# A change to a kernel

A Trainium2 kernel in Tile for eight cores. Each change is traced through the code before it is run; then its result is given, and at the end why.

## The inputs

From the reference program:

~~~python
D_MODEL = 1024
BATCH = 1
SEQ = 1024
DEPTH = 1
N_META = 16
HEAD_DIM = 64
ATTN_HEADS = (D_MODEL // 2) // HEAD_DIM
KV_HEADS = 2
GQA_GROUP = ATTN_HEADS // KV_HEADS
ATTN_WIDTH = ATTN_HEADS * HEAD_DIM
KV_WIDTH = KV_HEADS * HEAD_DIM
LRU_WIDTH = D_MODEL // 2
LRU_BLOCKS = 8
LRU_BLOCK = LRU_WIDTH // LRU_BLOCKS
LRU_C = 8.0
CONV_WIDTH = 4
WINDOW = 128
BLOCK = 128
PAD = BLOCK - N_META
MIX_WIDTH = ATTN_WIDTH + LRU_WIDTH
IN_WIDTH = ATTN_WIDTH + 2 * KV_WIDTH + 2 * LRU_WIDTH
D_FF = 4 * D_MODEL
EPS = 1e-6
NEG = -1e30
kernel_name = "hymba_griffin_swa_sink_hybrid"
_drawn_inputs = setup_float32
def setup_float32(seed: int = 0) -> dict:
    key = jax.random.key(0)
    ks = jax.random.split(key, 20)
    f32 = jnp.float32
    def nrm(k, shape, scale):
        return jax.random.normal(k, shape, f32) * scale
    u = jax.random.uniform(ks[10], (DEPTH, LRU_WIDTH), f32, 0.9, 0.999)
    a0 = u ** (1.0 / LRU_C)
    lru_lambda = jnp.log(a0) - jnp.log1p(-a0)
    return {
        "x": nrm(ks[0], (BATCH, SEQ, D_MODEL), 1.0),
        "meta_tokens": nrm(ks[1], (N_META, D_MODEL), 1.0),
        "g_pre_mix": 1.0 + nrm(ks[2], (DEPTH, D_MODEL), 0.05),
        "w_in": nrm(ks[3], (DEPTH, D_MODEL, IN_WIDTH), D_MODEL ** -0.5),
        "conv_w": nrm(ks[4], (DEPTH, CONV_WIDTH, LRU_WIDTH), CONV_WIDTH ** -0.5),
        "conv_b": nrm(ks[5], (DEPTH, LRU_WIDTH), 0.01),
        "w_a": nrm(ks[6], (DEPTH, LRU_BLOCKS, LRU_BLOCK, LRU_BLOCK), LRU_BLOCK ** -0.5),
        "b_a": nrm(ks[7], (DEPTH, LRU_WIDTH), 0.01),
        "w_x": nrm(ks[8], (DEPTH, LRU_BLOCKS, LRU_BLOCK, LRU_BLOCK), LRU_BLOCK ** -0.5),
        "b_x": nrm(ks[9], (DEPTH, LRU_WIDTH), 0.01),
        "lru_lambda": lru_lambda,
        "attn_sinks": nrm(ks[11], (DEPTH, ATTN_HEADS), 0.5),
        "w_out": nrm(ks[12], (DEPTH, MIX_WIDTH, D_MODEL), MIX_WIDTH ** -0.5),
        "g_post_mix": 1.0 + nrm(ks[13], (DEPTH, D_MODEL), 0.05),
        "g_pre_ffn": 1.0 + nrm(ks[14], (DEPTH, D_MODEL), 0.05),
        "w_ff1": nrm(ks[15], (DEPTH, D_MODEL, D_FF), D_MODEL ** -0.5),
        "w_ff2": nrm(ks[16], (DEPTH, D_FF, D_MODEL), D_FF ** -0.5),
        "g_post_ffn": 1.0 + nrm(ks[17], (DEPTH, D_MODEL), 0.05),
    }
def setup_float32(seed=0):
    import zlib
    import numpy as np
    out = dict(_drawn_inputs(seed))
    spreads = {}
    factors = {'b_a': 33.567, 'b_x': 25.66, 'attn_sinks': 8.0}
    for name, (base, spread) in spreads.items():
        noise = np.random.default_rng([zlib.crc32(name.encode()), seed]).standard_normal(out[name].shape)
        drawn = base * np.exp(spread * noise) if base else spread * noise
        out[name] = __import__('jax').numpy.asarray(drawn.astype(out[name].dtype))
    for name, factor in factors.items():
        out[name] = (out[name] * factor).astype(out[name].dtype)
    return out
def setup_inputs():
    return {k: jnp.asarray(v).astype(jnp.bfloat16) for k, v in setup_float32(0).items()}
~~~

## The kernel

This version passes the check below. Lines that stand in the diff are not repeated here, as marked.

~~~python
import concourse.bass as bass
import concourse.tile as tile
from concourse import mybir
from concourse.libnrt import (
    CoreAddress,
    get_dma_mask_from_physical,
    logical_to_physical_core_id,
)
from concourse.masks import make_identity
BF = mybir.dt.bfloat16
F32 = mybir.dt.float32
ACT = mybir.ActivationFunctionType
OP = mybir.AluOpType
AX = mybir.AxisListType
POOL = mybir.EngineType.Pool
SP = mybir.EngineType.SP
N_ARMS = 512
GROUP = [list(range(8))]
NEG = -1e30
EPS = 1e-6
def input_shard_spec():
    return {
        "conv_w": (None, None, "hbm"),
        "conv_b": (None, "hbm"),
        "w_a": (None, "hbm", None, None),
        "b_a": (None, "hbm"),
        "w_x": (None, "hbm", None, None),
        "b_x": (None, "hbm"),
        "lru_lambda": (None, "hbm"),
        "attn_sinks": (None, "hbm"),
        "w_ff1": (None, None, "hbm"),
        "w_ff2": (None, "hbm", None),
    }
def _route(arm, r):
    base = arm.logical - arm.logical % 8
    me = logical_to_physical_core_id(arm.logical, arm.node_id_4)
    to = logical_to_physical_core_id(base + r, arm.node_id_4)
    c = CoreAddress.from_physical(to)
    return dict(
        pid=c.pnc,
        routing_id=c.rid,
        dma_engine_mask=get_dma_mask_from_physical(me, to),
    )
def _n_engines(arm, src, dst):
    base = arm.logical - arm.logical % 8
    s = logical_to_physical_core_id(base + src, arm.node_id_4)
    d = logical_to_physical_core_id(base + dst, arm.node_id_4)
    return bin(get_dma_mask_from_physical(s, d)).count("1")
def kernel(tc, ins, outs):
    nc = tc.nc
    with (
        tc.sbuf_pool(name="const", bufs=1) as const,
        tc.sbuf_pool(name="work", bufs=2) as work,
        tc.psum_pool(name="psum", bufs=1) as psum,
    ):
        _body(tc, nc, ins, outs, const, work, psum)
def _body(tc, nc, ins, outs, const, work, psum):
    out = outs[0][0]
    x_in = ins["x"][0]
    w_in = ins["w_in"][0].rearrange("(k p) c -> p k c", p=128)
    w_out = ins["w_out"][0]
    def ps(name):
        return psum.tile([128, 512], F32, name=name, tag="g", bufs=3)
# ... lines 64 to 71 stand in the diff
    w_xr = const.tile([128, 8, 256], BF, name="w_xr")
    w_yr = const.tile([128, 8, 256], BF, name="w_yr")
    w_q = const.tile([128, 8, 256], BF, name="w_q")
    w_k = const.tile([128, 8, 128], BF, name="w_k")
    w_v = const.tile([128, 8, 64], BF, name="w_v")
    wo = const.tile([128, 4, 1024], BF, name="wo")
    ff1 = [const.tile([128, 8, 512], BF, name=f"ff1_{i}") for i in range(4)]
    ff2 = [const.tile([128, 4, 1024], BF, name=f"ff2_{i}") for i in range(4)]
# ... lines 80 to 133 stand in the diff
    gom = const.tile([128, 1024], BF, name="gom")
    gof = const.tile([128, 1024], BF, name="gof")
# ... lines 136 to 147 stand in the diff
            ld2(out=dst[i * 64 : i * 64 + 64, :, i * 64 : i * 64 + 64], in_=blocks[i])
# ... lines 149 to 243 stand in the diff
                for k in range(8):
                    nc.tensor.matmul(
                        zxv[:, t, :], w_xr[:, k, t * 128 : t * 128 + 128], ut[:, k, 109:256],
                        start=k == 0, stop=k == 7,
                    )
            xr = work.tile([128, 2, 147], BF, name=f"xr_{n}", tag="xr")
            nc.scalar.copy(xr[:], zxv)
            zc = ps(f"zc_{n}")
            zcv = zc[:, 0:288].rearrange("p (t c) -> p t c", t=2)
            for t in range(2):
                for j in range(4):
                    nc.tensor.matmul(
                        zcv[:, t, :], diag[:, t, j, :], xr[:, t, j : j + 144], start=j == 0, stop=j == 3
                    )
            xc = work.tile([128, 2, 144], BF, name=f"xc_{n}", tag="xc")
            for t in range(2):
                nc.vector.tensor_scalar(
                    out=xc[:, t, :], in0=zcv[:, t, :], scalar1=cbf[:, t : t + 1], scalar2=None, op0=OP.add
                )
            th = []
            for what, wb, bias in (("r", wab, ba), ("i", wxb, bx)):
                zg = ps(f"zg{what}_{n}")
                zgv = zg[:, 0:288].rearrange("p (t c) -> p t c", t=2)
                for t in range(2):
                    nc.tensor.matmul(zgv[:, t, :], wb[:, t, :], xc[:, t, :], start=True, stop=False)
                    nc.tensor.matmul(
                        zgv[:, t, :], bias[0:1, t * 128 : t * 128 + 128], ones[:], start=False, stop=True
                    )
                tt = work.tile([128, 2, 144], F32, name=f"th{what}_{n}", tag=f"th{what}", bufs=1)
                nc.scalar.activation(tt[:], zgv, ACT.Tanh, scale=0.5)
                th.append(tt)
            thr, thi = th
            ylog = work.tile([128, 2, 144], F32, name=f"ylog_{n}", tag="ylog", bufs=1)
            for t in range(2):
                nc.vector.tensor_scalar(
                    out=ylog[:, t, :], in0=thr[:, t, :], scalar1=1.0, scalar2=c4[:, t : t + 1],
                    op0=OP.add, op1=OP.mult,
                )
            tn = work.tile([128, 2, 144], F32, name=f"tn_{n}", tag="tn", bufs=1)
            nc.scalar.activation(tn[:], ylog[:], ACT.Tanh, scale=0.5)
            a = work.tile([128, 2, 144], F32, name=f"a_{n}", tag="a")
            nc.scalar.activation(a[:], ylog[:], ACT.Exp)
            ex = work.tile([128, 2, 2], F32, name=f"ex_{n}", tag="ex")
            ysum = work.tile([128, 2], F32, name=f"ysum_{n}", tag="ysum")
            nc.vector.tensor_reduce(out=ysum[:], in_=ylog[:, :, 0:128], axis=AX.X, op=OP.add)
            nc.scalar.activation(ex[:, :, 0], ysum[:], ACT.Exp)
            root = work.tile([128, 2, 144], F32, name=f"root_{n}", tag="root", bufs=1)
            nc.scalar.activation(root[:], tn[:], ACT.Sqrt, scale=-1.0)
            ic = work.tile([128, 2, 144], F32, name=f"ic_{n}", tag="ic", bufs=1)
            nc.vector.scalar_tensor_tensor(
                out=ic[:], in0=thi[:], scalar=1.0, in1=xc[:], op0=OP.add, op1=OP.mult
            )
            a1 = work.tile([128, 2, 144], F32, name=f"a1_{n}", tag="a1", bufs=1)
            nc.vector.scalar_tensor_tensor(
                out=a1[:], in0=a[:], scalar=1.0, in1=ic[:], op0=OP.add, op1=OP.mult
            )
            u = work.tile([128, 2, 144], F32, name=f"u_{n}", tag="u")
# ... lines 301 to 310 stand in the diff
                ag[w][:], ex[:].rearrange("p t e -> p (t e)"), remote_sem=s_ag[w], repeat="R p f -> S p R f"
            )
            cc.wait_inc(s_ag[w], inc, acquire=[ag[w][:]])
            def fold(keep, skip, init, name):
                av = ag[w][:, :, 0:4:2]
                hv = ag[w][:, :, 1:4:2]
                kb = keep[:].unsqueeze(2).to_broadcast([128, 8, 2])
                sb = skip[:].unsqueeze(2).to_broadcast([128, 8, 2])
                am = work.tile([128, 8, 2], F32, name=f"am_{name}", tag="am")
                hm = work.tile([128, 8, 2], F32, name=f"hm_{name}", tag="hm")
                nc.vector.tensor_tensor(out=am[:], in0=av, in1=kb, op=OP.mult)
                nc.vector.tensor_tensor(out=hm[:], in0=hv, in1=kb, op=OP.mult)
                nc.vector.tensor_tensor(out=am[:], in0=am[:], in1=sb, op=OP.add)
                st = work.tile([128, 2, 8], F32, name=f"st_{name}", tag=f"st_{name}", bufs=1)
                for t in range(2):
                    nc.vector.tensor_tensor_scan(
                        st[:, t, :], am[:, :, t], hm[:, :, t],
# ... lines 328 to 334 stand in the diff
                for k in range(8):
                    nc.tensor.matmul(
# ... lines 337 to 360 stand in the diff
                nc.tensor.matmul(zk[:, 0:256], w_k[:, k, :], ut[:, k, :], start=k == 0, stop=k == 7)
            kt = work.tile([128, 256], BF, name=f"kt_{n}", tag="kt")
            nc.scalar.copy(kt[:], zk[:, 0:256])
            zv = ps(f"zv_{n}")
            for b in range(2):
                for k in range(8):
                    nc.tensor.matmul(
                        zv[:, b * 64 : b * 64 + 64], ut[:, k, b * 128 : b * 128 + 128], w_v[:, k, :],
                        start=k == 0, stop=k == 7,
                    )
            v = work.tile([128, 2, 64], BF, name=f"v_{n}", tag="v")
            nc.scalar.copy(v[:], zv[:, 0:128].rearrange("p (b d) -> p b d", b=2))
            zq = ps(f"zq_{n}")
            for t in range(2):
                for k in range(8):
                    nc.tensor.matmul(
                        zq[:, t * 128 : t * 128 + 128], w_q[:, k, t * 128 : t * 128 + 128],
                        ut[:, k, 128:256], start=k == 0, stop=k == 7,
                    )
            qt = work.tile([128, 2, 128], BF, name=f"qt_{n}", tag="qt")
            nc.scalar.copy(qt[:], zq[:, 0:256].rearrange("p (t c) -> p t c", t=2))
            rm = work.tile([128, 4], F32, name=f"rm_{n}", tag="rm")
            sc = []
            for i in range(2):
                s = ps(f"s{i}_{n}")
                rows = slice(i * 64, i * 64 + 64)
                for j in range(2):
                    o = s[:, j * 256 : j * 256 + 256]
                    nc.tensor.matmul(o, qt[rows, j, :], kt[rows, :], start=True, stop=False)
                    nc.tensor.matmul(o, ident[:], mask[w][:], start=False, stop=True)
                nc.vector.tensor_reduce(
                    out=rm[:, 2 * i : 2 * i + 2], in_=s[:].rearrange("p (j c) -> p j c", j=2),
                    axis=AX.X, op=OP.max,
                )
                sc.append(s)
            m = work.tile([128, 4], F32, name=f"m_{n}", tag="m")
            nc.vector.scalar_tensor_tensor(
                out=m[:], in0=rm[:], scalar=0.125, in1=sinkf[:], op0=OP.mult, op1=OP.max
            )
            nm = work.tile([128, 4], F32, name=f"nm_{n}", tag="nm")
            nc.vector.tensor_scalar(out=nm[:], in0=m[:], scalar1=-1.0, scalar2=None, op0=OP.mult)
            sm = work.tile([128, 4], F32, name=f"sm_{n}", tag="sm")
            nc.vector.tensor_tensor(out=sm[:], in0=sinkf[:], in1=nm[:], op=OP.add)
            es = work.tile([128, 4], F32, name=f"es_{n}", tag="es")
            nc.scalar.activation(es[:], sm[:], ACT.Exp)
            den = work.tile([128, 4], F32, name=f"den_{n}", tag="den")
            pr = work.tile([128, 4, 256], BF, name=f"pr_{n}", tag="pr", bufs=1)
            for h in range(4):
                nc.scalar.activation(
                    pr[:, h, :], sc[h // 2][:, h % 2 * 256 : h % 2 * 256 + 256], ACT.Exp,
                    bias=nm[:, h : h + 1], scale=0.125, accum_out=den[:, h : h + 1],
                )
            nc.vector.tensor_tensor(out=den[:], in0=den[:], in1=es[:], op=OP.add)
            rd = work.tile([128, 4], F32, name=f"rd_{n}", tag="rd")
            nc.vector.reciprocal(out=rd[:], in_=den[:])
            for h in range(4):
                nc.vector.tensor_scalar(
                    out=pr[:, h, :], in0=pr[:, h, :], scalar1=rd[:, h : h + 1], scalar2=None, op0=OP.mult
                )
            pp = psum.tile([128, 8, 128], BF, name=f"pp_{n}", tag="g", bufs=3)
            for h in range(4):
                for b in range(2):
                    nc.tensor.transpose(pp[:, 2 * h + b, :], pr[:, h, b * 128 : b * 128 + 128], ident[:])
            pt = work.tile([128, 8, 128], BF, name=f"ptr_{n}", tag="ptr", bufs=1)
            nc.vector.tensor_copy(pt[:, 0:4, :], pp[:, 0:4, :])
            nc.scalar.copy(pt[:, 4:8, :], pp[:, 4:8, :])
            zo = ps(f"zo_{n}")
            zov = zo[:, 0:256].rearrange("p (j c) -> p j c", j=2)
            for h in range(4):
                i, j = h // 2, h % 2
                for b in range(2):
                    nc.tensor.matmul(
                        zov[i * 64 : i * 64 + 64, j, :], v[:, b, :], pt[:, 2 * h + b, :],
                        start=b == 0, stop=b == 1,
# ... lines 435 to 474 stand in the diff
            )
            r2s[w] = r2
            if w == 0:
                carry[0] = fold(mates, nmates, None, "all")
        def ffn(w):
            n = f"w{w}"
            act = const.tile([128, 16, 128], BF, name=f"act_{n}")
            for i in range(4):
                z = psum.tile([128, 4, 128], F32, name=f"zf{i}_{n}", tag="ff1", bufs=2)
                for j in range(4):
                    for k in range(8):
                        nc.tensor.matmul(
                            z[:, j, :], ff1[i][:, k, j * 128 : j * 128 + 128], h2t[w][:, k, :],
                            start=k == 0, stop=k == 7,
                        )
                rl = work.tile([128, 4, 128], F32, name=f"rl{i}_{n}", tag="rl")
                nc.scalar.activation(rl[:], z[:], ACT.Relu)
# ... lines 492 to 498 stand in the diff
                    nc.tensor.matmul(
# ... lines 500 to 523 stand in the diff
                if r_ == 0:
                    nc.sync.dma_start(out=out[w * 512 : w * 512 + 128, :], in_=fin[:])
                    total = sum(_n_engines(arm, s, 0) for s in range(2, 8))
                    cc.wait_inc(s_out[w], total, acquire=[orx[w][:]])
                    nc.sync.dma_start(
                        out=out[w * 512 + 128 : w * 512 + 512, :].rearrange("(g p) d -> p g d", p=128),
                        in_=orx[w][:],
                    )
                elif g:
                    rows = slice(p * 64, p * 64 + 64)
                    cc.remote_dma(
                        orx[w][rows, g - 1, :], fin[rows, :], remote_sem=s_out[w], **_route(arm, 0)
                    )
        mixer(0)
        mixer(1)
        ffn(0)
        ffn(1)
~~~

## The check

Each version is built for the chip and then run in the instruction-level simulator with its race detector on. The run must end, and the outputs must be finite and agree with the reference within bounds. A version can fail by a data race, a semaphore race, a deadlock, NaN or inf, wrong values, a read of memory that it has not written, or a refusal by the build. The simulator fills memory that was never written with NaN and refuses most reads of bytes that still belong to an earlier tile. Tile gives a tile its slot at its first write; tiles of one tag take their slots in the order in which the code first writes them, while other ready work may be reordered; a deadlock over slots is found when the kernel is built.

## Change 1, to the kernel above

~~~diff
--- before.py
+++ after.py
@@ -64,8 +64,8 @@
     def acc(name):
         return psum.tile([128, 512], F32, name=name, tag="acc", bufs=3)
     ag = [const.tile([128, 8, 4], F32, name=f"ag{w}") for w in range(2)]
-    mrx = [const.tile([128, 1024], BF, name=f"mrx{w}") for w in range(2)]
-    frx = [const.tile([128, 1024], BF, name=f"frx{w}") for w in range(2)]
+    mrx = [[const.tile([128, 512], BF, name=f"mrx{w}{d}") for d in range(2)] for w in range(2)]
+    frx = [[const.tile([128, 512], BF, name=f"frx{w}{d}") for d in range(2)] for w in range(2)]
     orx = [const.tile([128, 3, 1024], BF, name=f"orx{w}") for w in range(2)]
     xo = [const.tile([128, 1024], BF, name=f"xo{w}") for w in range(2)]
     xh = [const.tile([128, 1024], BF, name=f"xh{w}") for w in range(2)]
@@ -80,54 +80,11 @@
     mask = [const.tile([128, 256], BF, name=f"mask{w}") for w in range(2)]
     before = const.tile([128, 8], F32, name="before")
     mates = const.tile([128, 8], F32, name="mates")
-    nc.gpsimd.memset(before[:], 0.0)
-    nc.gpsimd.memset(mates[:], 0.0)
-    for w in range(2):
-        nc.gpsimd.memset(mask[w][:], 0.0)
-        nc.gpsimd.affine_select(
-            out=mask[w][:, 0:128], in_=mask[w][:, 0:128], compare_op=OP.is_gt,
-            fill=NEG, base=0, pattern=[[1, 128]], channel_multiplier=-1,
-        )
-        nc.gpsimd.affine_select(
-            out=mask[w][:, 128:256], in_=mask[w][:, 128:256], compare_op=OP.is_ge,
-            fill=NEG, base=0, pattern=[[-1, 128]], channel_multiplier=1,
-        )
-    for arm in tc.SwitchCoreId([POOL, SP], n=N_ARMS):
-        r = arm.logical % 8
-        g, p = r // 2, r % 2
-        for w in range(2):
-            b = w * 4 + g
-            nc.sync.dma_start(out=xo[w][:], in_=x_in[b * 128 : b * 128 + 128, :])
-            if b == 0:
-                nc.gpsimd.memset(xh[0][0:112, :], 0.0)
-                nc.sync.dma_start(out=xh[0][112:128, :], in_=ins["meta_tokens"][:, :])
-                nc.gpsimd.memset(mask[0][:, 0:112], NEG)
-            else:
-                nc.sync.dma_start(out=xh[w][:], in_=x_in[b * 128 - 128 : b * 128, :])
-            if w == 0:
-                nc.sync.dma_start(out=w_xr[:], in_=w_in[:, :, 768 + p * 256 : 1024 + p * 256])
-                nc.sync.dma_start(out=w_k[:, :, 0:64], in_=w_in[:, :, 512 + p * 64 : 576 + p * 64])
-                nc.sync.dma_start(out=w_v[:], in_=w_in[:, :, 640 + p * 64 : 704 + p * 64])
-                nc.sync.dma_start(out=w_q[:], in_=w_in[:, :, p * 256 : 256 + p * 256])
-                nc.sync.dma_start(out=w_yr[:], in_=w_in[:, :, 1280 + p * 256 : 1536 + p * 256])
-        for half in range(2):
-            lo = half * 512 + p * 256
-            nc.sync.dma_start(
-                out=wo[:, 2 * half : 2 * half + 2, :],
-                in_=w_out[lo : lo + 256, :].rearrange("(k p) d -> p k d", p=128),
-            )
-        nc.gpsimd.memset(mates[:, p:8:2], 1.0)
-        if g:
-            nc.gpsimd.memset(before[:, p : 2 * g : 2], 1.0)
     ident = const.tile([128, 128], BF, name="ident")
     make_identity(nc, ident[:])
-    lam = const.tile([128, 2], BF, name="lam")
-    cw = const.tile([128, 2, 4], BF, name="cw")
-    cb = const.tile([128, 2], BF, name="cb")
+    vec = const.tile([32, 128], BF, name="vec")
     ba = const.tile([1, 256], BF, name="ba")
     bx = const.tile([1, 256], BF, name="bx")
-    gpm = const.tile([128, 8], BF, name="gpm")
-    gpf = const.tile([128, 8], BF, name="gpf")
     sink = const.tile([128, 4], BF, name="sink")
     wab = const.tile([128, 2, 128], BF, name="wab")
     wxb = const.tile([128, 2, 128], BF, name="wxb")
@@ -136,12 +93,13 @@
     nc.vector.memset(wab[:], 0.0)
     nc.vector.memset(wxb[:], 0.0)
     ld = nc.scalar.dma_start
-    ld(out=lam[:], in_=ins["lru_lambda"][0].rearrange("(t p) -> p t", p=128))
-    ld(out=gpm[:], in_=ins["g_pre_mix"][0].rearrange("(k p) -> p k", p=128))
-    for t in range(2):
-        ld(out=cw[:, t, :], in_=ins["conv_w"][0][:, t * 128 : t * 128 + 128].rearrange("w p -> p w"))
-    ld(out=cb[:], in_=ins["conv_b"][0].rearrange("(t p) -> p t", p=128))
+    ld(out=vec[0:8, :], in_=ins["g_pre_mix"][0].rearrange("(k p) -> k p", p=128))
+    ld(out=vec[16:18, :], in_=ins["lru_lambda"][0].rearrange("(t p) -> t p", p=128))
+    ld(out=vec[18:26, :], in_=ins["conv_w"][0].rearrange("w (t p) -> (w t) p", p=128))
+    ld(out=vec[26:28, :], in_=ins["conv_b"][0].rearrange("(t p) -> t p", p=128))
+    ld(out=vec[8:16, :], in_=ins["g_pre_ffn"][0].rearrange("(k p) -> k p", p=128))
     ld2 = nc.gpsimd.dma_start
+    ld2(out=vec[28:32, :], in_=ins["g_pre_ffn"][0, 0:512].rearrange("(k p) -> k p", p=128))
     for dst, src in ((wab, "w_a"), (wxb, "w_x")):
         blocks = ins[src][0].rearrange("(t i) c d -> i c t d", i=2)
         for i in range(2):
@@ -149,95 +107,186 @@
     ld2(out=ba[:], in_=ins["b_a"][:, :])
     ld2(out=bx[:], in_=ins["b_x"][:, :])
     ld2(out=sink[:], in_=ins["attn_sinks"][0:1, :].to_broadcast([128, 4]))
-    ld2(out=gpf[:], in_=ins["g_pre_ffn"][0].rearrange("(k p) -> p k", p=128))
-    ld2(out=gom[:], in_=ins["g_post_mix"][0:1, :].to_broadcast([128, 1024]))
-    ld2(out=gof[:], in_=ins["g_post_ffn"][0:1, :].to_broadcast([128, 1024]))
     w1 = ins["w_ff1"][0].rearrange("(k p) f -> p k f", p=128)
     w2 = ins["w_ff2"][0].rearrange("(k p) d -> p k d", p=128)
-    for i in range(4):
-        nc.sync.dma_start(out=ff1[i][:], in_=w1[:, :, i * 512 : i * 512 + 512])
-    for i in range(4):
-        nc.sync.dma_start(out=ff2[i][:], in_=w2[:, i * 4 : i * 4 + 4, :])
+    nc.vector.memset(xh[0][0:112, :], 0.0)
+    with tc.manual_schedule(engines={SP}):
+        for arm in tc.SwitchCoreId([SP], n=N_ARMS):
+            r = arm.logical % 8
+            g, p = r // 2, r % 2
+            for w in range(2):
+                b = w * 4 + g
+                nc.sync.dma_start(out=xo[w][:], in_=x_in[b * 128 : b * 128 + 128, :])
+                if b == 0:
+                    nc.sync.dma_start(out=xh[0][112:128, :], in_=ins["meta_tokens"][:, :])
+                else:
+                    nc.sync.dma_start(out=xh[w][:], in_=x_in[b * 128 - 128 : b * 128, :])
+                if w == 0:
+                    nc.sync.dma_start(out=w_xr[:], in_=w_in[:, :, 768 + p * 256 : 1024 + p * 256])
+                    nc.sync.dma_start(out=w_k[:, :, 0:64], in_=w_in[:, :, 512 + p * 64 : 576 + p * 64])
+                    nc.sync.dma_start(out=w_v[:], in_=w_in[:, :, 640 + p * 64 : 704 + p * 64])
+                    nc.sync.dma_start(out=w_q[:], in_=w_in[:, :, p * 256 : 256 + p * 256])
+                    nc.sync.dma_start(out=w_yr[:], in_=w_in[:, :, 1280 + p * 256 : 1536 + p * 256])
+            for half in range(2):
+                lo = half * 512 + p * 256
+                nc.sync.dma_start(
+                    out=wo[:, 2 * half : 2 * half + 2, :],
+                    in_=w_out[lo : lo + 256, :].rearrange("(k p) d -> p k d", p=128),
+                )
+        nc.sync.dma_start(out=gom[:], in_=ins["g_post_mix"][0:1, :].to_broadcast([128, 1024]))
+        for i in range(4):
+            nc.sync.dma_start(out=ff1[i][:], in_=w1[:, :, i * 512 : i * 512 + 512])
+        for i in range(4):
+            nc.sync.dma_start(out=ff2[i][:], in_=w2[:, i * 4 : i * 4 + 4, :])
+        nc.sync.dma_start(out=gof[:], in_=ins["g_post_ffn"][0:1, :].to_broadcast([128, 1024]))
+    nc.gpsimd.memset(before[:], 0.0)
+    nc.gpsimd.memset(mates[:], 0.0)
+    nc.gpsimd.memset(mask[0][:], 0.0)
+    nc.gpsimd.affine_select(
+        out=mask[0][:, 0:128], in_=mask[0][:, 0:128], compare_op=OP.is_gt,
+        fill=NEG, base=0, pattern=[[1, 128]], channel_multiplier=-1,
+    )
+    nc.gpsimd.affine_select(
+        out=mask[0][:, 128:256], in_=mask[0][:, 128:256], compare_op=OP.is_ge,
+        fill=NEG, base=0, pattern=[[-1, 128]], channel_multiplier=1,
+    )
+    nc.gpsimd.tensor_copy(mask[1][:], mask[0][:])
+    for arm in tc.SwitchCoreId([POOL], n=N_ARMS):
+        r = arm.logical % 8
+        g, p = r // 2, r % 2
+        if g == 0:
+            nc.gpsimd.memset(mask[0][:, 0:112], NEG)
+        nc.gpsimd.memset(mates[:, p:8:2], 1.0)
+        if g:
+            nc.gpsimd.memset(before[:, p : 2 * g : 2], 1.0)
+    vt = psum.tile([128, 32], BF, name="vt", tag="g", bufs=3)
+    nc.tensor.transpose(vt[:], vec[:], ident[0:32, 0:32])
+    vf = const.tile([128, 32], F32, name="vf")
+    nc.vector.tensor_copy(vf[:], vt[:])
+    gpmf, gpff, cbf = vf[:, 0:8], vf[:, 8:16], vf[:, 26:28]
     c4 = const.tile([128, 2], F32, name="c4")
-    nc.scalar.activation(c4[:], lam[:], ACT.Softplus, scale=-1.0)
+    nc.scalar.activation(c4[:], vf[:, 16:18], ACT.Softplus, scale=-1.0)
     nc.vector.tensor_scalar(out=c4[:], in0=c4[:], scalar1=-4.0, scalar2=None, op0=OP.mult)
-    cwf = const.tile([128, 2, 4], F32, name="cwf")
-    nc.vector.tensor_copy(cwf[:], cw[:])
-    cbf = const.tile([128, 2], F32, name="cbf")
-    nc.vector.tensor_copy(cbf[:], cb[:])
-    gpmf = const.tile([128, 8], F32, name="gpmf")
-    nc.vector.tensor_copy(gpmf[:], gpm[:])
-    gpff = const.tile([128, 8], F32, name="gpff")
-    nc.vector.tensor_copy(gpff[:], gpf[:])
-    sinkf = const.tile([128, 4], F32, name="sinkf")
-    nc.vector.tensor_copy(
-        sinkf[:].rearrange("p (i j) -> p i j", i=2), sink[:].rearrange("p (j i) -> p i j", i=2)
-    )
-    ones = const.tile([1, 144], BF, name="ones")
-    nc.vector.memset(ones[:], 1.0)
-    mhalf = const.tile([128, 2], F32, name="mhalf")
-    nc.vector.memset(mhalf[:], -0.5)
-    nmask = const.tile([128, 8], F32, name="nmask")
-    nc.vector.tensor_scalar(out=nmask[:], in0=before[:], scalar1=-1.0, scalar2=1.0, op0=OP.mult, op1=OP.add)
-    nmates = const.tile([128, 8], F32, name="nmates")
-    nc.vector.tensor_scalar(out=nmates[:], in0=mates[:], scalar1=-1.0, scalar2=1.0, op0=OP.mult, op1=OP.add)
     diag = const.tile([128, 2, 4, 128], BF, name="diag")
     for t in range(2):
         for j in range(4):
-            nc.vector.tensor_scalar(
-                out=diag[:, t, j, :], in0=ident[:], scalar1=cwf[:, t, j : j + 1], scalar2=None, op0=OP.mult
-            )
-    nc.vector.tensor_copy(w_k[:, :, 64:128], w_k[:, :, 0:64])
-    def rstd32(src, name):
-        ss = work.tile([128, 2], F32, name=f"ss_{name}", tag="ss", bufs=4)
-        j1 = work.tile([128, 512], BF, name=f"j1_{name}", tag="j1", bufs=1)
-        j2 = work.tile([128, 512], BF, name=f"j2_{name}", tag="j2", bufs=1)
-        nc.scalar.activation(j1[:], src[:, 0:512], ACT.Square, accum_out=ss[:, 0:1])
-        nc.vector.tensor_tensor_reduce(
-            out=j2[:], in0=src[:, 512:1024], in1=src[:, 512:1024], scale=1.0, scalar=0.0,
-            op0=OP.mult, op1=OP.add, accum_out=ss[:, 1:2],
+            c = 18 + 2 * j + t
+            nc.gpsimd.tensor_scalar(
+                out=diag[:, t, j, :], in0=ident[:], scalar1=vf[:, c : c + 1], scalar2=None, op0=OP.mult
+            )
+    ones = const.tile([1, 144], BF, name="ones")
+    nc.vector.memset(ones[:], 1.0)
+    zero = const.tile([128, 144], F32, name="zero")
+    nc.vector.memset(zero[:], 0.0)
+    def late_params():
+        sinkf = const.tile([128, 4], F32, name="sinkf")
+        nc.vector.tensor_copy(
+            sinkf[:].rearrange("p (i j) -> p i j", i=2), sink[:].rearrange("p (j i) -> p i j", i=2)
         )
-        tot = work.tile([128, 1], F32, name=f"tot_{name}", tag="tot", bufs=4)
+        nmask = const.tile([128, 8], F32, name="nmask")
         nc.vector.tensor_scalar(
-            out=tot[:], in0=ss[:, 0:1], scalar1=ss[:, 1:2], scalar2=1024 * EPS, op0=OP.add, op1=OP.add
+            out=nmask[:], in0=before[:], scalar1=-1.0, scalar2=1.0, op0=OP.mult, op1=OP.add
         )
+        nmates = const.tile([128, 8], F32, name="nmates")
+        nc.vector.tensor_scalar(
+            out=nmates[:], in0=mates[:], scalar1=-1.0, scalar2=1.0, op0=OP.mult, op1=OP.add
+        )
+        nc.vector.tensor_copy(w_k[:, :, 64:128], w_k[:, :, 0:64])
+        return sinkf, nmask, nmates
+    def sumsq(eng, src, dst, name):
+        n = src.shape[1]
+        if eng is nc.scalar:
+            j1 = work.tile([128, n], BF, name=f"j1_{name}", tag="j1", bufs=1)
+            nc.scalar.activation(j1[:], src, ACT.Square, accum_out=dst)
+        else:
+            j2 = work.tile([128, n], BF, name=f"j2_{name}", tag="j2", bufs=1)
+            nc.vector.tensor_tensor_reduce(
+                out=j2[:], in0=src, in1=src, scale=1.0, scalar=0.0,
+                op0=OP.mult, op1=OP.add, accum_out=dst,
+            )
+    def rstd32(a, b, name):
         r = work.tile([128, 1], F32, name=f"r_{name}", tag="r", bufs=4)
-        nc.gpsimd.tensor_tensor(out=r[:], in0=tot[:], in1=mhalf[:, 0:1], op=OP.pow)
+        if b is None:
+            nc.gpsimd.tensor_scalar(
+                out=r[:], in0=a, scalar1=1024 * EPS, scalar2=-0.5, op0=OP.add, op1=OP.pow
+            )
+        else:
+            e = work.tile([128, 1], F32, name=f"e_{name}", tag="e", bufs=4)
+            nc.vector.tensor_scalar(out=e[:], in0=a, scalar1=1024 * EPS, scalar2=None, op0=OP.add)
+            nc.gpsimd.tensor_scalar(
+                out=r[:], in0=b, scalar1=e[:], scalar2=-0.5, op0=OP.add, op1=OP.pow
+            )
         return r
-    def flip(dst, src, gain, name):
-        pt = psum.tile([128, 8, 128], BF, name=f"pt_{name}", tag="g", bufs=3)
-        for k in range(8):
-            nc.tensor.transpose(pt[:, k, :], src[:, k * 128 : k * 128 + 128], ident[:])
+    def evict_flip(dst, pt, gain):
         nc.vector.tensor_tensor(
-            out=dst[:, 0:4, :], in0=pt[:, 0:4, :],
-            in1=gain[:, 0:4].unsqueeze(2).to_broadcast([128, 4, 128]), op=OP.mult,
+            out=dst[:, 0:6, :], in0=pt[:, 0:6, :],
+            in1=gain[:, 0:6].unsqueeze(2).to_broadcast([128, 6, 128]), op=OP.mult,
         )
-        for k in range(4, 8):
+        for k in range(6, 8):
             nc.scalar.activation(dst[:, k, :], pt[:, k, :], ACT.Copy, scale=gain[:, k : k + 1])
     with tc.collective(
         replica_groups=GROUP,
-        shared_outs=[t[:] for t in (*ag, *mrx, *frx, *orx)],
-        sems=8,
+        shared_outs=[t[:] for t in (*ag, *mrx[0], *mrx[1], *frx[0], *frx[1], *orx)],
+        sems=12,
     ) as cc:
-        s_ag, s_mix, s_f, s_out = (cc.sems[2 * i : 2 * i + 2] for i in range(4))
+        s_ag, s_mix, s_f, s_out = (
+            cc.sems[0:2], (cc.sems[2:4], cc.sems[4:6]), (cc.sems[6:8], cc.sems[8:10]), cc.sems[10:12]
+        )
         def swap(dst, src, sem):
             for arm in tc.SwitchCoreId([POOL], n=N_ARMS):
                 cc.remote_dma(dst[:], src[:], remote_sem=sem, **_route(arm, arm.logical % 8 ^ 1))
-            cc.wait_inc(sem, 16, acquire=[dst[:]])
+            cc.wait_inc(sem, 16, acquire=[dst[:]], expected_ns=1200)
         carry = [None, None]
         hres = [None, None]
         h2t = [None, None]
         r2s = [None, None]
+        def pair_norm(zs, scale, rx, sems, gain, res, dst, name):
+            ss = work.tile([128, 2], F32, name=f"ssp_{name}", tag="ssp")
+            vg = []
+            for d in range(2):
+                cols = slice(d * 512, d * 512 + 512)
+                mp = work.tile([128, 512], BF, name=f"mp{d}_{name}", tag=f"mp{d}", bufs=1)
+                for lo, eng in ((0, nc.scalar), (256, nc.vector)):
+                    o, i = mp[:, lo : lo + 256], zs[d][:, lo : lo + 256]
+                    if eng is nc.scalar:
+                        nc.scalar.activation(o, i, ACT.Copy, scale=1.0 if scale is None else scale[:])
+                    elif scale is None:
+                        nc.vector.tensor_copy(o, i)
+                    else:
+                        nc.vector.tensor_scalar(out=o, in0=i, scalar1=scale[:], scalar2=None, op0=OP.mult)
+                swap(rx[d], mp, sems[d])
+                mix = work.tile([128, 512], BF, name=f"mix{d}_{name}", tag=f"mix{d}", bufs=1)
+                nc.vector.tensor_tensor(out=mix[:], in0=mp[:], in1=rx[d][:], op=OP.add)
+                sumsq(nc.scalar, mix[:], ss[:, d : d + 1], f"p{d}{name}")
+                mg = work.tile([128, 512], BF, name=f"mg{d}_{name}", tag=f"mg{d}", bufs=1)
+                nc.vector.tensor_tensor(out=mg[:], in0=mix[:], in1=gain[:, cols], op=OP.mult)
+                vg.append(mg)
+            r = rstd32(ss[:, 0:1], ss[:, 1:2], name)
+            r32 = work.tile([128, 1], F32, name=f"r32_{name}", tag="r32")
+            nc.vector.tensor_scalar(out=r32[:], in0=r[:], scalar1=32.0, scalar2=None, op0=OP.mult)
+            for d in range(2):
+                cols = slice(d * 512, d * 512 + 512)
+                nc.vector.scalar_tensor_tensor(
+                    out=dst[:, cols], in0=vg[d][:], scalar=r32[:], in1=res[:, cols], op0=OP.mult, op1=OP.add
+                )
+        sinkf = nmask = nmates = None
         def mixer(w):
+            nonlocal sinkf, nmask, nmates
             n = f"w{w}"
             ut = work.tile([128, 8, 256], BF, name=f"ut_{n}", tag="ut")
-            for src, col, what in ((xo[w], 128, "o"), (xh[w], 0, "h")):
-                r = rstd32(src, what + n)
-                xs = work.tile([128, 1024], BF, name=f"xs{what}_{n}", tag="xs", bufs=1)
+            ssx = work.tile([128, 2], F32, name=f"ssx_{n}", tag="ssx")
+            sumsq(nc.scalar, xo[w][:], ssx[:, 0:1], "o" + n)
+            sumsq(nc.vector, xh[w][:], ssx[:, 1:2], "h" + n)
+            for i, src, col, what in ((0, xo[w], 128, "o"), (1, xh[w], 0, "h")):
+                r = rstd32(ssx[:, i : i + 1], None, what + n)
+                xs = work.tile([128, 1024], BF, name=f"xs{what}_{n}", tag=f"xs{what}", bufs=1)
                 nc.vector.tensor_scalar(
                     out=xs[:], in0=src[:], scalar1=r[:], scalar2=32.0, op0=OP.mult, op1=OP.mult
                 )
-                flip(ut[:, :, col : col + 128], xs, gpmf, what + n)
+                pt = psum.tile([128, 8, 128], BF, name=f"pt_{what}{n}", tag="g", bufs=3)
+                for k in range(8):
+                    nc.tensor.transpose(pt[:, k, :], xs[:, k * 128 : k * 128 + 128], ident[:])
+                evict_flip(ut[:, :, col : col + 128], pt, gpmf)
             zx = ps(f"zx_{n}")
             zxv = zx[:, 0:294].rearrange("p (t c) -> p t c", t=2)
             for t in range(2):
@@ -301,10 +350,10 @@
             nc.vector.scalar_tensor_tensor(
                 out=u[:], in0=root[:], scalar=0.5, in1=a1[:], op0=OP.mult, op1=OP.mult
             )
-            hl = work.tile([128, 2, 128], F32, name=f"hl_{n}", tag="hl", bufs=1)
+            hl = work.tile([128, 2, 144], F32, name=f"hl_{n}", tag="hl", bufs=1)
             for t in range(2):
                 nc.vector.tensor_tensor_scan(
-                    hl[:, t, :], a[:, t, 0:128], u[:, t, 0:128], 0.0, op0=OP.mult, op1=OP.add
+                    hl[:, t, :], a[:, t, :], u[:, t, :], 0.0, op0=OP.mult, op1=OP.add
                 )
             nc.vector.tensor_copy(ex[:, :, 1], hl[:, :, 127])
             inc = cc.remote_dma_broadcast_einops(
@@ -328,7 +377,8 @@
                         0.0 if init is None else init[:, t, 7:8], op0=OP.mult, op1=OP.add,
                     )
                 return st
-            h0 = fold(before, nmask, carry[0], f"in_{n}")
+            if w == 0:
+                sinkf, nmask, nmates = late_params()
             zy = ps(f"zy_{n}")
             zyv = zy[:, 0:256]
             for t in range(2):
@@ -337,24 +387,30 @@
                         zyv[:, t * 128 : t * 128 + 128], w_yr[:, k, t * 128 : t * 128 + 128],
                         ut[:, k, 128:256], start=k == 0, stop=k == 7,
                     )
-            yr = work.tile([128, 256], F32, name=f"yr_{n}", tag="yr")
-            nc.scalar.copy(yr[:], zyv)
             ysq = work.tile([128, 256], F32, name=f"ysq_{n}", tag="ysq", bufs=1)
-            nc.scalar.activation(ysq[:], yr[:], ACT.Square)
-            nc.gpsimd.tensor_scalar(
-                out=ysq[:], in0=ysq[:], scalar1=0.044715 * 0.7978845608028654, scalar2=0.7978845608028654,
-                op0=OP.mult, op1=OP.add,
-            )
+            nc.scalar.activation(ysq[:], zyv, ACT.Square, scale=(0.044715 * 0.7978845608028654) ** 0.5)
             yin = work.tile([128, 256], F32, name=f"yin_{n}", tag="yin", bufs=1)
-            nc.gpsimd.tensor_tensor(out=yin[:], in0=ysq[:], in1=yr[:], op=OP.mult)
+            nc.vector.scalar_tensor_tensor(
+                out=yin[:], in0=ysq[:], scalar=0.7978845608028654, in1=zyv, op0=OP.add, op1=OP.mult
+            )
             nc.scalar.activation(yin[:], yin[:], ACT.Tanh)
-            nc.gpsimd.tensor_scalar(
-                out=yin[:], in0=yin[:], scalar1=1.0, scalar2=0.5, op0=OP.add, op1=OP.mult
-            )
             gy = work.tile([128, 2, 128], F32, name=f"gy_{n}", tag="gy")
-            nc.gpsimd.tensor_tensor(
-                out=gy[:], in0=yin[:].rearrange("p (t c) -> p t c", t=2),
-                in1=yr[:].rearrange("p (t c) -> p t c", t=2), op=OP.mult,
+            nc.vector.scalar_tensor_tensor(
+                out=gy[:].rearrange("p t c -> p (t c)"), in0=yin[:], scalar=1.0, in1=zyv,
+                op0=OP.add, op1=OP.mult,
+            )
+            cum = work.tile([128, 2, 144], F32, name=f"cum_{n}", tag="cum", bufs=1)
+            for t in range(2):
+                nc.vector.tensor_tensor_scan(
+                    cum[:, t, :], a[:, t, :], zero[:], 1.0, op0=OP.mult, op1=OP.add
+                )
+            g1 = work.tile([128, 2, 128], F32, name=f"g1_{n}", tag="g1")
+            nc.vector.scalar_tensor_tensor(
+                out=g1[:], in0=hl[:, :, 16:144], scalar=0.5, in1=gy[:], op0=OP.mult, op1=OP.mult
+            )
+            g2 = work.tile([128, 2, 128], F32, name=f"g2_{n}", tag="g2")
+            nc.vector.scalar_tensor_tensor(
+                out=g2[:], in0=cum[:, :, 16:144], scalar=0.5, in1=gy[:], op0=OP.mult, op1=OP.mult
             )
             zk = ps(f"zk_{n}")
             for k in range(8):
@@ -435,40 +491,32 @@
                     )
             cat = work.tile([128, 4, 128], BF, name=f"cat_{n}", tag="cat")
             nc.scalar.copy(cat[:, 0:2, :], zov)
-            hs = work.tile([128, 2, 144], F32, name=f"hs_{n}", tag="hs", bufs=1)
-            for t in range(2):
-                nc.vector.tensor_tensor_scan(
-                    hs[:, t, :], a[:, t, :], u[:, t, :], h0[:, t, 7:8], op0=OP.mult, op1=OP.add
-                )
-            nc.vector.tensor_tensor(out=cat[:, 2:4, :], in0=hs[:, :, 16:144], in1=gy[:], op=OP.mult)
-            mp = work.tile([128, 1024], BF, name=f"mp_{n}", tag="mp", bufs=1)
+            h0 = fold(before, nmask, carry[0], f"in_{n}")
+            for t in range(2):
+                nc.vector.scalar_tensor_tensor(
+                    out=cat[:, 2 + t, :], in0=g2[:, t, :], scalar=h0[:, t, 7:8], in1=g1[:, t, :],
+                    op0=OP.mult, op1=OP.add,
+                )
+            zs = []
             for d in range(2):
                 z = acc(f"zm{d}_{n}")
                 for c in range(4):
                     nc.tensor.matmul(
                         z[:], cat[:, c, :], wo[:, c, d * 512 : d * 512 + 512], start=c == 0, stop=c == 3
                     )
-                if d == 0:
-                    nc.scalar.copy(mp[:, 0:512], z[:])
-                else:
-                    nc.vector.tensor_copy(mp[:, 512:1024], z[:])
-            swap(mrx[w], mp, s_mix[w])
-            mix = work.tile([128, 1024], BF, name=f"mix_{n}", tag="mix")
-            nc.vector.tensor_tensor(out=mix[:], in0=mp[:], in1=mrx[w][:], op=OP.add)
-            r = rstd32(mix, "m" + n)
-            mg = work.tile([128, 1024], BF, name=f"mg_{n}", tag="mg", bufs=1)
-            nc.vector.tensor_tensor(out=mg[:], in0=mix[:], in1=gom[:], op=OP.mult)
-            r32 = work.tile([128, 1], F32, name=f"r32_{n}", tag="r32")
-            nc.vector.tensor_scalar(out=r32[:], in0=r[:], scalar1=32.0, scalar2=None, op0=OP.mult)
+                zs.append(z)
             h = const.tile([128, 1024], BF, name=f"h_{n}")
-            nc.vector.scalar_tensor_tensor(
-                out=h[:], in0=mg[:], scalar=r32[:], in1=xo[w][:], op0=OP.mult, op1=OP.add
-            )
+            pair_norm(zs, None, mrx[w], s_mix[w], gom, xo[w], h, "m" + n)
             hres[w] = h
             ht = const.tile([128, 8, 128], BF, name=f"ht_{n}")
-            flip(ht, h, gpff, "f" + n)
+            pt = psum.tile([128, 8, 128], BF, name=f"pt_f{n}", tag="g", bufs=3)
+            for k in range(8):
+                nc.tensor.transpose(pt[:, k, :], h[:, k * 128 : k * 128 + 128], ident[:])
+            evict_flip(ht[:], pt, gpff)
             h2t[w] = ht
-            rr = rstd32(h, "f" + n)
+            ssh = work.tile([128, 1], F32, name=f"ssh_{n}", tag="ssh")
+            sumsq(nc.scalar, h[:], ssh[:], "f" + n)
+            rr = rstd32(ssh[:], None, "f" + n)
             r2 = const.tile([128, 1], F32, name=f"r2_{n}")
             nc.vector.tensor_scalar(
                 out=r2[:], in0=rr[:], scalar1=rr[:], scalar2=1024.0, op0=OP.mult, op1=OP.mult
@@ -492,7 +540,7 @@
                 nc.vector.tensor_tensor(
                     out=act[:, i * 4 : i * 4 + 4, :], in0=rl[:], in1=rl[:], op=OP.mult
                 )
-            fp = work.tile([128, 1024], BF, name=f"fp_{n}", tag="mp", bufs=1)
+            zs = []
             for d in range(2):
                 z = acc(f"z2{d}_{n}")
                 for c in range(16):
@@ -500,24 +548,9 @@
                         z[:], act[:, c, :], ff2[c // 4][:, c % 4, d * 512 : d * 512 + 512],
                         start=c == 0, stop=c == 15,
                     )
-                if d == 0:
-                    nc.scalar.activation(fp[:, 0:512], z[:], ACT.Copy, scale=r2s[w][:])
-                else:
-                    nc.vector.tensor_scalar(
-                        out=fp[:, 512:1024], in0=z[:], scalar1=r2s[w][:], scalar2=None, op0=OP.mult
-                    )
-            swap(frx[w], fp, s_f[w])
-            f = work.tile([128, 1024], BF, name=f"f_{n}", tag="mix")
-            nc.vector.tensor_tensor(out=f[:], in0=fp[:], in1=frx[w][:], op=OP.add)
-            r = rstd32(f, "e" + n)
-            fg = work.tile([128, 1024], BF, name=f"fg_{n}", tag="mg", bufs=1)
-            nc.vector.tensor_tensor(out=fg[:], in0=f[:], in1=gof[:], op=OP.mult)
-            r32 = work.tile([128, 1], F32, name=f"r32f_{n}", tag="r32")
-            nc.vector.tensor_scalar(out=r32[:], in0=r[:], scalar1=32.0, scalar2=None, op0=OP.mult)
+                zs.append(z)
             fin = const.tile([128, 1024], BF, name=f"fin_{n}")
-            nc.vector.scalar_tensor_tensor(
-                out=fin[:], in0=fg[:], scalar=r32[:], in1=hres[w][:], op0=OP.mult, op1=OP.add
-            )
+            pair_norm(zs, r2s[w], frx[w], s_f[w], gof, hres[w], fin, "e" + n)
             for arm in tc.SwitchCoreId([POOL, SP], n=N_ARMS):
                 r_ = arm.logical % 8
                 g, p = r_ // 2, r_ % 2
~~~

### Trace

1. Hunks in order.
 - Receive buffers: `mrx`, `frx` become two [128,512] tiles per window.
 - Setup: the `[POOL, SP]` switch splits into an SP switch inside `tc.manual_schedule(engines={SP})` and a POOL switch. Column vectors go through `vec` [32,128], a transpose into `vt` (tag `g`) and `vf`. `mask[1]` is a copy.
 - Helpers: `late_params`, `sumsq`, `rstd32`, `evict_flip`; `sems=12`; `pair_norm`.
 - Mixer: `xs` gets two tags; `hl` grows to 144 columns; `yr`, `hs` go; `cum`, `g1`, `g2` come; `fold` moves after attention.
 - Tails: `mix`, `mg`, `mp` split by half; the FFN tail uses `pair_norm`.

2. Is every row of `vec` written before `nc.tensor.transpose(vt[:], vec[:], ident[0:32, 0:32])`? Loads cover 0:8, 16:18, 18:26, 26:28, 8:16, and `ld2(out=vec[28:32, :]` fills the rest. That is 32 rows. Operand shapes: input [32,128], identity [32,32], output [128,32] BF in PSUM, same dtype as the input. Closed.

3. Do the columns mean what their readers assume? Conv: `"w (t p) -> (w t) p"` puts tap w, block t in row 18+2w+t; the reader uses `c = 18 + 2 * j + t`. First j=0,t=0: 18; middle j=2,t=1: 23; last j=3,t=1: 25. Lambda is 16:18, bias 26:28, gains 0:8 and 8:16, all matching. `diag` is now built on GpSimd from SBUF operands only, which is legal. `vt` is evicted by VectorE, not GpSimd. Closed.

4. Could the halo block be wrong now that `nc.vector.memset(xh[0][0:112, :], 0.0)` runs on every core? For b=0 the DMA fills 112:128, so all 128 rows exist. For b≠0 the DMA overwrites the whole tile after the memset, a write-after-write that Tile orders. Both arms issue one DMA into `xh[0]`. The SP order has no wait on anything later than this early memset, so no cycle arises.

5. Masks: the copy to `mask[1]` is before the POOL switch, where only `g == 0` sets `mask[0][:, 0:112]`. The old condition b = 4w+g = 0 is w=0, g=0. The copy stays on the same partitions, so the Trainium skill's warning on Pool instructions reading another core's partitions does not bite. Equal.

6. `late_params()` runs in `mixer(0)` before `zy`. Readers: `w_k[:, :, 64:128]` by `zk`, `sinkf` by `m`, `nmask` by the moved `fold`, `nmates` by the final fold. All come after, and `nonlocal` keeps the names for w=1. No unwritten read.

7. Norm arithmetic: with `b is None`, (a+1024·EPS)^-0.5; otherwise `e` = a+1024·EPS and (b+e)^-0.5. With the factor 32 both equal rsqrt(mean+EPS). GpSimd takes one [P,1] SBUF scalar and one immediate. The old code already used `OP.pow` on GpSimd in a two-tensor form; the new form is `tensor_scalar`. The zero halo rows give a finite power. No fault found in the printed lines.

8. Does the linear split of the recurrence hold? Old: `hs` scans 144 columns from h0. New: `hl` scans from 0, and `cum` scans `a` with `zero` from 1.0, giving the running product. At column c, hs = hl + cum·h0. Outputs use 16:144, 128 columns, in `g1`, `g2`; `cat` = g2·h0+g1. The exported state remains `hl[:, :, 127]`, whose scan prefix is unchanged. Closed.

9. GELU: ysq = k·0.044715·z² through the square-rooted scale; yin = (ysq+k)·z; gy = (tanh+1)·z; the missing 0.5 is in both `g1` and `g2`. Each VectorE instruction has one PSUM input (`zyv`), within the Trainium skill's limit of one PSUM tensor input.

10. PSUM slots: `g` 3 + `acc` 3 + `ff1` 2 = 8 banks. `zy` now lives until `gy`, which needs only `yin`, not `zk` or later tiles. `zx`…`zo` first writes stay in order; `s0`, `s1`, `pp` fill three slots as before. `zs` holds two of three `acc` slots and both are drained by `pair_norm`. No slot cycle.

11. Bank collision: ScalarE reads `zs[d][:, 0:256]`, VectorE `256:512` of the same bank. The Trainium skill (PSUM page) makes read against read a collision too. Tile serializes a same-bank pair of two engines within a tensor, so these are ordered. `evict_flip` at 0:6 and 6:8 likewise.

12. Semaphores: slices are 0:2, 2:4, 4:6, 6:8, 8:10, 10:12, twelve in all. The first swap (w=0,d=0) uses mix sem 2, a middle one (w=1,d=1) sem 5, the last FFN swap sem 9. Each gets one send and one `wait_inc(sem, 16`. Is 16 still right for half the columns? `_n_engines` counts engines by the route's mask, with no shape in it, and the route is unchanged. Each `rx[d]` is its own buffer, written by its peer once. No two increments can meet one wait.

13. Exchange order: each core sends half 0, waits for half 0, sends half 1, waits. Even if the wait blocks the next send, the partner's half 0 does not depend on this core's half 1. No cycle. `mp0`, `mp1` with `bufs=1` are reused across four calls; the send is a tracked reader and `mix` another, so reuse waits for both.

14. `pair_norm` data: both `ss` columns are written before `rstd32`; `mg0`, `mg1` are different tags, so holding both is safe. `dst[:, 0:512]` and `512:1024` cover `h` and `fin` before transposes and output DMAs.

15. Space needs bytes, since `xs`, `j1`, `j2`, `g1`, `g2`, `cum` grow. Constants per partition:
 - receive buffers 256+4096+4096+12288 = 20736;
 - `xo`, `xh` 8192;
 - input weights 15360; `wo` 8192; FFN 65536;
 - masks and flags 1088; `ident`, `vec` 512; `ba`, `bx`, `sink`, `wab`, `wxb` 2080; `gom`, `gof` 4096;
 - `vf`, `c4`, `diag`, `ones`, `zero`, late parameters 3168;
 - `h`, `ht`, `r2`, `act`, `fin` 20544.
 Sum: 149504.

16. Work, with 32-byte padding:
 - `ut` 8192; `ssx`, two `xs`, `r`, `e` 4416; `j1`+`j2` 4096;
 - `xr`, `xc` 2368; seven single 1152 tiles 8064; `a`, `u` 4608;
 - `ex`, `ysum`, `hl`, `cum` 2432; fold tiles 448;
 - `ysq`, `yin`, `gy`, `g1`, `g2` 8192;
 - `kt`, `v`, `qt` 2560; statistics 448; `pr`, `ptr`, `cat` 6144;
 - pair tiles and small ones 6336; `rl` 4096.
 Sum: 62400. Total 211904 against about 208 KiB (about 212,800). It fits with about 900 bytes left; any reserve of the builder beyond the 16 KiB scratch is not printed.

17. Weighing: no certain fault stands. The riskiest new access is the paired eviction and swap through single-buffered `mp0`/`mp1`, closed in steps 11 to 13. The remaining risk is a refusal by the build, from the thin space margin first. The forecast is a pass.

Verdict before the run: it passes the check (chance of passing: 80 in 100).

### Result

The version was refused by the build.

~~~text
AssertionError: tensor_scalar on nc.gpsimd: op0=add and op1=pow must each be one of bypass, add, subtract, mult, max, min, is_equal, is_gt, is_ge, is_le, is_lt, the Pool engine's TENSOR_SCALAR op set (neuron-cc: NCC_IXCG966 "Instruction engine check failed (Pool)"; a bit-vector op pair is a Vector-engine-only form there, NCC_IBIR766). not_equal and the bit-vector ops run on nc.vector.tensor_scalar; divide, pow, mod and abs_max on neither engine's tensor_scalar
~~~

## Trying a fix

The message refuses a `tensor_scalar` on `nc.gpsimd` with `op0=add` and `op1=pow`: the Pool engine's set for that instruction has `add` but no `pow`, and `nc.vector.tensor_scalar` has no `pow` either. Both branches of the new `rstd32` issue this form, with `scalar2=-0.5`. The version before the change made the sum with a VectorE `tensor_scalar` and took the power with `nc.gpsimd.tensor_tensor(..., in1=mhalf[:, 0:1], op=OP.pow)`, which passed. The change dropped `mhalf` and fused the add into the power. A repair can form the sum first and give `pow` back to the two-tensor instruction, in both branches. Since every caller goes through `rstd32`, mending it there covers them all. The other new Pool `tensor_scalar`, for `diag`, uses only `mult`, which is in the set.

~~~diff
--- before.py
+++ after.py
@@ -179,4 +179,6 @@
     zero = const.tile([128, 144], F32, name="zero")
     nc.vector.memset(zero[:], 0.0)
+    mhalf = const.tile([128, 1], F32, name="mhalf")
+    nc.vector.memset(mhalf[:], -0.5)
     def late_params():
         sinkf = const.tile([128, 4], F32, name="sinkf")
@@ -207,14 +209,12 @@
     def rstd32(a, b, name):
         r = work.tile([128, 1], F32, name=f"r_{name}", tag="r", bufs=4)
+        e = work.tile([128, 1], F32, name=f"e_{name}", tag="e", bufs=4)
         if b is None:
-            nc.gpsimd.tensor_scalar(
-                out=r[:], in0=a, scalar1=1024 * EPS, scalar2=-0.5, op0=OP.add, op1=OP.pow
-            )
+            nc.vector.tensor_scalar(out=e[:], in0=a, scalar1=1024 * EPS, scalar2=None, op0=OP.add)
         else:
-            e = work.tile([128, 1], F32, name=f"e_{name}", tag="e", bufs=4)
-            nc.vector.tensor_scalar(out=e[:], in0=a, scalar1=1024 * EPS, scalar2=None, op0=OP.add)
-            nc.gpsimd.tensor_scalar(
-                out=r[:], in0=b, scalar1=e[:], scalar2=-0.5, op0=OP.add, op1=OP.pow
-            )
+            nc.vector.tensor_scalar(
+                out=e[:], in0=a, scalar1=b, scalar2=1024 * EPS, op0=OP.add, op1=OP.add
+            )
+        nc.gpsimd.tensor_tensor(out=r[:], in0=e[:], in1=mhalf[:], op=OP.pow)
         return r
     def evict_flip(dst, pt, gain):
~~~

Both branches now use instruction forms that the version before the change already built and ran, and no `pow` is left in a `tensor_scalar`. `mhalf` is written before the first call and takes 32 bytes, so the trace's margin falls by 32 bytes. Tag `e` keeps its four slots. The refusal came while the code was being built, so the thin space total, the manual SP schedule and the swaps are still untested; they are the remaining risk. Chance of passing: 77 in 100.

The patched version passed the check.

The patched version passed the check; it was not run on a chip. The run confirms that the refusal came from the power's instruction form, and that space, the manual SP schedule and the swaps stopped nothing. The patch cures the fault for the check. It gives up the fused add and power on Pool: each norm now has its addition on VectorE first. The bound of about 900 spare bytes rests on the trace's totals.

## Why change 1 failed

What decides the case is that an op is legal for an instruction form on an engine, not for the engine alone. The rule comes from the tool's message. Before the change the lines were protected because Pool took the power in a two-tensor instruction, with `mhalf` as the exponent, while the additions stayed on VectorE.

On a chip. The build refuses this version, so no program exists and nothing reaches a chip.

The trace in hindsight. Step 7 went wrong. It noticed "The old code already used `OP.pow` on GpSimd in a two-tensor form; the new form is `tensor_scalar`" and then closed with "No fault found in the printed lines". It checked the arithmetic and the kinds of operand, as if an op legal in one instruction form were legal in the other on the same engine. The removal of `mhalf` and of the separate `tensor_tensor` should have raised legality as an open question. The printed lines only hint at the limit; the tool's op list decides it.

The sums of steps 15 and 16 hold: the listed groups give 149504 and 62400, in all 211904. Step 17 named the thin space margin as the first risk of a refusal. The patched version takes 32 bytes more for `mhalf` and was built, so space was not the fault.

Step 13 says that each core waits for half 0 before it sends half 1. That is not what runs: `cc.wait_inc` by default executes nothing and holds no engine, and this core's later reads and writes of `rx[d]` wait for the count. Its finding of no cycle stands.

To carry over. When a change moves an op into another instruction form or onto another engine, check each op against that form's own op set on that engine. Here `pow` builds in a `tensor_tensor` on `nc.gpsimd` but is in the `tensor_scalar` set of neither `nc.gpsimd` nor `nc.vector`.
